# A change to a kernel

A Trainium2 kernel in raw Bass. Each change is traced through the code before it is run; then its result is given, and at the end why.

## The inputs

From the reference program:

~~~python
D_MODEL = 1024
BATCH = 1
SEQ = 512
DEPTH = 1
HEAD_DIM = 64
DSA_HEADS = 8
DSA_LATENT = 128
IDX_HEADS = 8
IDX_DIM = 32
DSA_TOPK_MAX = 256
NSA_HEADS = 8
NSA_KV_HEADS = 2
NSA_GROUP = NSA_HEADS // NSA_KV_HEADS
CMP_LEN = 32
CMP_STRIDE = 16
CMP_HIDDEN = 128
SLC_LEN = 64
SLC_TOPN = 16
WINDOW = 512
FORCE_BONUS = 1e6
Q_BLOCK = 128
D_FF = 4 * D_MODEL
RMS_EPS = 1e-6
NEG_INF = -1e30
WIDTH_A = DSA_HEADS * HEAD_DIM
WIDTH_B = NSA_HEADS * HEAD_DIM
NSA_KV_W = NSA_KV_HEADS * HEAD_DIM
COL_SIZES = (WIDTH_A, DSA_LATENT, IDX_HEADS * IDX_DIM, IDX_DIM, IDX_HEADS,
             WIDTH_B, 6 * NSA_KV_W, 3 * NSA_HEADS, 2 * D_MODEL)
D_IN = WIDTH_A + DSA_LATENT + IDX_HEADS * IDX_DIM + IDX_DIM + IDX_HEADS + WIDTH_B + 6 * NSA_KV_W + 3 * NSA_HEADS + 2 * D_MODEL
kernel_name = "hybrid_dsa_nsa_gated_block"
_drawn_inputs = setup_inputs
def setup_inputs(seed: int = 0) -> dict:
    key = jax.random.key(seed)
    ks = jax.random.split(key, 24)
    f32 = jnp.float32
    L, dh = DEPTH, HEAD_DIM
    def nrm(k, shape, scale):
        return jax.random.normal(k, shape, f32) * scale
    def gain(k, n):
        return 1.0 + 0.05 * jax.random.normal(k, (DEPTH, n), f32)
    return {
        "x": nrm(ks[0], (BATCH, SEQ, D_MODEL), 1.0),
        "g_mix": gain(ks[1], D_MODEL),
        "w_in": nrm(ks[2], (L, D_MODEL, D_IN), D_MODEL ** -0.5),
        "g_q_a": gain(ks[3], dh),
        "g_k_a": gain(ks[4], dh),
        "g_lat_a": gain(ks[5], DSA_LATENT),
        "w_uk_a": nrm(ks[6], (L, DSA_LATENT, dh), DSA_LATENT ** -0.5),
        "w_uv_a": nrm(ks[7], (L, DSA_LATENT, dh), DSA_LATENT ** -0.5),
        "g_q_b": gain(ks[8], dh),
        "g_kc_b": gain(ks[9], dh),
        "g_ks_b": gain(ks[10], dh),
        "g_kw_b": gain(ks[11], dh),
        "pe_cmp_b": nrm(ks[12], (L, CMP_LEN, dh), 0.1),
        "phi_k1_b": nrm(ks[13], (L, CMP_LEN * dh, CMP_HIDDEN), (CMP_LEN * dh) ** -0.5),
        "phi_k2_b": nrm(ks[14], (L, CMP_HIDDEN, dh), CMP_HIDDEN ** -0.5),
        "phi_v1_b": nrm(ks[15], (L, CMP_LEN * dh, CMP_HIDDEN), (CMP_LEN * dh) ** -0.5),
        "phi_v2_b": nrm(ks[16], (L, CMP_HIDDEN, dh), CMP_HIDDEN ** -0.5),
        "w_up_a": nrm(ks[17], (L, WIDTH_A, D_MODEL), WIDTH_A ** -0.5),
        "w_up_b": nrm(ks[18], (L, WIDTH_B, D_MODEL), WIDTH_B ** -0.5),
        "w_out": nrm(ks[19], (L, D_MODEL, D_MODEL), D_MODEL ** -0.5),
        "g_mlp": gain(ks[20], D_MODEL),
        "w_ff1": nrm(ks[21], (L, D_MODEL, D_FF), D_MODEL ** -0.5),
        "w_ff2": nrm(ks[22], (L, D_FF, D_MODEL), D_FF ** -0.5),
    }
def setup_inputs(seed=0):
    import zlib
    import numpy as np
    out = dict(_drawn_inputs(seed))
    spreads = {}
    factors = {'g_q_a': 5.941,
     'g_k_a': 7.701,
     'g_lat_a': 3.301,
     'g_q_b': 8.0,
     'g_kc_b': 23.464,
     'g_ks_b': 8.0,
     'g_kw_b': 8.0,
     'pe_cmp_b': 3.113}
    for name, (base, spread) in spreads.items():
        noise = np.random.default_rng([zlib.crc32(name.encode()), seed]).standard_normal(out[name].shape)
        drawn = base * np.exp(spread * noise) if base else spread * noise
        out[name] = __import__('jax').numpy.asarray(drawn.astype(out[name].dtype))
    for name, factor in factors.items():
        out[name] = (out[name] * factor).astype(out[name].dtype)
    return out
~~~

## The kernel

This version passes the check below. Parts that the changes do not touch are left out, as marked.

~~~python
from contextlib import ExitStack
import concourse.bass as bass
from concourse import mybir
F32 = mybir.dt.float32
F32R = mybir.dt.float32r
ALU = mybir.AluOpType
ACT = mybir.ActivationFunctionType
AX = mybir.AxisListType
P = 128
BANK = 512
SLC_LEN, SLC_TOPN, WINDOW, TOPK_MAX = 64, 16, 512, 256
CMP_LEN, CMP_STRIDE = 32, 16
# ... lines 13 to 22 left out
TT, KT = S // P, D // P
# ... lines 24 to 30 left out
SLOT = 1024
SLOTS = 4
AHEAD = SLOTS - 1
# ... lines 34 to 50 left out
R_GMLP, R_LAT = 0, KT
# ... lines 52 to 54 left out
NG = R_PX + CMP_LEN // 2
# ... lines 56 to 69 left out
PLAIN = 2
# ... lines 71 to 80 left out
def hybrid_layer(nc, xT, x, panels_w, gains_w, small_w, phi1_w, out):
# ... lines 82 to 88 left out
    assert max(size) == SLOT
# ... lines 90 to 93 left out
    OUT0, FF1, FF2 = first["w_out"], first["w_ff1"], first["w_ff2"]
# ... lines 95 to 108 left out
    assert p == OUT0
# ... lines 110 to 164 left out
    def fill(n, until=UP_A_ATOM, now=None):
        nonlocal next_atom
        for _ in range(min(n, until - next_atom)):
# ... lines 168 to 189 left out
            if done and (t + 1 == len(tiles) or tiles[t + 1][3] != tiles[t][3]):
                split_until(last_panel[t] + AHEAD)
# ... lines 192 to 245 left out
    assert next_split == OUT0 + AHEAD
    FF1_BANKS = 7
    B_SS = 7
    PAIRS = (NFF - PLAIN) // 2
    assert FF1 % SLOTS == 0 and FF2 % SLOTS == 0 and PLAIN == 2 and PAIRS % 2
# ... lines 251 to 278 left out
        elif kind in ("cmpS", "cmpPT", "cmpO", "kc", "kcT", "kwT", "qaT", "fac"):
# ... lines 280 to 289 left out
    for f in range(PLAIN):
        bank.use(("ff1", f), (f + KT) % FF1_BANKS)
    bank.use("ss", B_SS)
    for n in range(PAIRS):
        for i in range(4):
            bank.use(("pair", n, i), n % 2 * 4 + i)
    for b in range(8):
        bank.use(("y", b), b)
    rounded = ["ki"] + INDEX_HALVES + ["ksT", "ksT", "kaT"]
    rounded += [("qbT", tt, half) for tt in range(TT) for half in range(2) for _ in range(2)]
    rounded += [(kind, *a) for kind, *a in script if kind in ("kcT", "kwT", "qaT")
                for _ in range(1 if kind == "kcT" else 2)]
    QA_TURN = {(half, tt): n for n, (tt, half) in enumerate(QA_ORDER)}
    ROUNDED = {key: i + 1 for i, key in enumerate(rounded)}
    QUERIES = {key: n for n, key in enumerate(key for key in dict.fromkeys(rounded) if key[0] in ("qbT", "qaT"))}
    released = {}
    n_used = 0
    for c in range(len(PROJ)):
        for i in range(3):
            n_used += 1
            released[4 * c + i] = ("used", n_used)
        released[4 * c + 3] = ("full", ("proj", c, TT - 1))
    for t, tile in enumerate(tiles):
        for p in range(tile[3], last_panel[t] + 1):
            released[p] = ("full", ("tile", t))
    for i in range(KT):
        released[OUT0 + i] = ("full", ("out", i))
    for f in range(NFF):
# ... lines 318 to 324 stand in the diff
        def sem(name):
            return ctx.enter_context(nc.semaphore(name))
        psum = ctx.enter_context(nc.psum_tensor("psum", [P, 8, BANK], F32))
        base = (nc.sbuf_base + 511) // 512 * 512
        names = set()
        def place(name, shape, at, dt=F32):
            assert name not in names
            names.add(name)
            return nc.alloc_sbuf_tensor_at(name, shape, dt, offset=base + at)
        K = 1024
        stage = place("stage", [P, SLOTS, SLOT], 0)
        w_lo = place("w_lo", [P, SLOTS, SLOT], 0, F32R)
        w_hi = place("w_hi", [P, SLOTS, SLOT], 16 * K, F32R)
        hT_hi = place("hT_hi", [P, KT, S], 32 * K, F32R)
        hT_lo = place("hT_lo", [P, KT, S], 48 * K, F32R)
        small = 64 * K
        def place_small(name, shape, dt=F32):
            nonlocal small
            n = 4
            for d in shape[1:]:
                n *= d
            t = place(name, shape, small, dt)
            small += (n + 31) // 32 * 32
            return t
        ident = place_small("ident", [P, P])
        ones = place_small("ones", [P, 2], F32R)
        spare = place_small("spare", [P, 2])
        gains = place_small("gains", [P, NG])
# ... lines 353 to 387 left out
        Z = small + 4 * K
# ... lines 389 to 391 left out
        x2T = place("x2T", [P, KT, S], Z + 96 * K)
# ... lines 393 to 444 left out
        a_hi = place("a_hi", [P, SLOTS, S], Z + 112 * K, F32R)
        sq2 = place("sq2", [P, 2, S], Z + 112 * K)
        sq2_sum = place("sq2_sum", [P, S], Z + 116 * K)
        h2 = place("h2", [P, KT, S], Z + 48 * K)
# ... lines 449 to 452 left out
        s_sum = [place(f"s_sum{i}", [P, 4, SLOT // 2], Z + k * K) for i, k in enumerate((64, 112))]
        s_lo = [place(f"s_lo{i}", [P, 4, SLOT // 2], Z + k * K, F32R) for i, k in enumerate((64, 112))]
        prod1 = place("prod1", [P, S // 2], Z + 120 * K)
        ss_st = place("ss_st", [P, 2, S], Z + 118 * K, F32R)
# ... lines 457 to 459 left out
        stage_loaded = [sem(f"stage_loaded{i}") for i in range(SLOTS)]
# ... lines 461 to 511 left out
        h2_done = sem("h2_done")
# ... lines 513 to 517 left out
        s34_done = sem("s34_done")
        form_hi = sem("form_hi")
        form_lo = sem("form_lo")
# ... lines 521 to 524 left out
        ss_hi_done = sem("ss_hi_done")
        ss_lo_done = sem("ss_lo_done")
# ... lines 527 to 539 left out
        def wait_full(eng, key):
            b, n = bank[key]
            eng.wait_ge(bank_full[b], n)
            return psum[:, b, :]
# ... lines 544 to 548 left out
        def wait_released(eng, p):
            kind, what = released[p]
# ... lines 551 to 566 left out
        def wait_probT_free(eng, u):
            n = u // G
            before = n - (2, 3, 3, 4, 3, 2, 2, 2)[n % 8]
            if before >= 0:
                wait_pv(eng, before)
        def panel_part(p, part):
            n = size[p]
            if part is None:
                return slice(0, n), PARTS
            return slice(part * n // PARTS, (part + 1) * n // PARTS), 1
        def drains_probT(u):
            return "vector" if units[u][0] == DSA and u % 2 else "scalar"
        def paired_before(p):
            return 2 * PAIRS if p >= FF2 else 0
        def wait_split(eng, p):
            if p in pool_panels:
                eng.wait_ge(pool_split_done, PARTS * (p - pool_panels[0] + 1))
            else:
                others = (len(pool_panels) if p > pool_panels[-1] else 0) + paired_before(p)
                eng.wait_ge(split_done, PARTS * (p + 1 - others))
        def hi_place(p):
            return w_hi[:, HI_ORDER[p % SLOTS] if p >= FF2 else p % SLOTS, :]
        def wait_loaded(eng, p):
            eng.wait_ge(stage_loaded[p % SLOTS], 16 * (p // SLOTS))
        def pair_panels(n):
# ... lines 592 to 598 stand in the diff
        def k_place(k):
            return slice((k // 2 + k % 2 * KT // 2) * P, (k // 2 + k % 2 * KT // 2 + 1) * P)
        def out_tile(m, tt):
            return (o_b[:, tt, :, :], tt) if m else (o_a[:, tt % 2, :, :], TT + tt)
        def gate_order(t):
            _, m, i = tiles[t][:3]
            return i if m else KT + i
        gates = gate_b[:, :, :].rearrange("p t (h b) -> p t h b", b=3)
        block = ctx.enter_context(nc.Block())
        @block.sync
        def _(sp):
            def load_panel(p):
                if p >= SLOTS:
                    wait_released(sp, p - SLOTS)
                src = panels_w[start_of[p]:start_of[p] + P * size[p]].rearrange("(q n) -> q n", q=P)
                sp.dma_start(stage[:, p % SLOTS, 0:size[p]], src).then_inc(stage_loaded[p % SLOTS], 16)
            def load_xT(k):
                sp.dma_start(xT_in[:, k, :], xT[k * P:(k + 1) * P, :]).then_inc(xT_loaded[k], 16)
            half = size[0] // 2
            for k in range(KT):
                load_xT(k)
                p, part = divmod(k, 2)
                src = panels_w[start_of[p]:start_of[p] + P * size[p]].rearrange("(q n) -> q n", q=P)
                cols = slice(part * half, (part + 1) * half)
                sp.dma_start(stage[:, p, cols], src[:, cols]).then_inc(first_loaded[k], 16)
            for tt in range(TT):
                sp.dma_start(x_in[:, tt, :], x[tt * P:(tt + 1) * P, :]).then_inc(x_loaded[tt], 16)
            sp.dma_start(gains[:, :], gains_w).then_inc(gains_loaded, 16)
# ... lines 627 to 631 left out
            for p in range(8, OUT0 + SLOTS):
                load_panel(p)
            sp.wait_ge(oT_lo_done, 2 * TT)
            sp.dma_start(x2T[:, :, :], xT[:, 0:S].rearrange("(k p) t -> p k t", p=P)).then_inc(x_reloaded, 16)
            for p in range(OUT0 + SLOTS, len(panels)):
                load_panel(p)
            for i, b in enumerate(Y_ORDER):
                sp.wait_ge(y_done, i + 1)
                sp.dma_start(out[b * P:(b + 1) * P, :], x2T[:, b, :]).then_inc(stored, 16)
            sp.wait_ge(stored, 16 * 8)
        CONSTS_ALL = 3 + 1 + 2 * H + 2 + 1
        @block.gpsimd
        def _(pool):
# ... lines 645 to 703 left out
            for kind, *a in script:
# ... lines 705 to 732 left out
                elif kind == "split" and a[0] in pool_panels:
# ... lines 734 to 736 left out
                    nc.gpsimd.tensor_tensor(w_lo[:, p % SLOTS, cols], stage[:, p % SLOTS, cols],
                                            w_hi[:, p % SLOTS, cols].bitcast(F32), ALU.subtract)\
# ... lines 739 to 744 left out
            for i in range(KT):
                pool.wait_ge(x2_squared, i + 1)
                if i:
                    pool.wait_ge(x2_added, i)
                    nc.gpsimd.tensor_tensor(sq2_sum[:, :], sq2_sum[:, :], sq2[:, i % 2, :], ALU.add)\
                        .then_inc(x2_added, 1)
                else:
                    nc.gpsimd.tensor_copy(sq2_sum[:, :], sq2[:, 0, :]).then_inc(x2_added, 1)
            for n in range(PAIRS):
                (a11, a12), (a21, _), _, _ = pair_panels(n)
                p = FF1 + PLAIN + 2 * n
                wait_loaded(pool, p)
                wait_loaded(pool, p + 1)
                if n >= 2:
                    wait_full(pool, ("pair", n - 2, 3))
                if n == 1:
                    wait_full(pool, "ss")
                nc.gpsimd.tensor_tensor(s_sum[n % 2][:, 2, :], a11, a21, ALU.subtract).then_inc(s34_done, 1)
                pool.wait_ge(s12_done, 2 * n + 2)
                nc.gpsimd.tensor_tensor(s_sum[n % 2][:, 3, :], a12, s_sum[n % 2][:, 1, :], ALU.subtract)\
                    .then_inc(s34_done, 1)
        @block.scalar
        def _(se):
            link = chained(se, act_chain)
            def copy(dst, src, scale=1.0):
                return nc.scalar.activation(dst, src, ACT.Copy, scale=scale)
            def round_panel(p, part=None):
                if p < SLOTS:
                    se.wait_ge(first_loaded[PARTS * p + part], 16)
                else:
                    se.wait_ge(stage_loaded[p % SLOTS], 16 * (p // SLOTS))
                cols, count = panel_part(p, part)
                copy(hi_place(p)[:, cols], stage[:, p % SLOTS, cols]).then_inc(hi_done, count)
# ... lines 778 to 782 left out
            def drain_rows(key, dst, n, tt):
                ps = wait_full(se, key)
                drained(copy(dst, ps[:, 0:n], xrstd[:, tt:tt + 1]), key)
# ... lines 786 to 788 left out
            def drain_T(key, dst, gain=None):
                ps = wait_full(se, key)
                scale = 1.0 if gain is None else gains[:, gain:gain + 1]
                drained(copy(dst, ps[:, 0:dst.shape[1]], scale), key)
            se.wait_ge(consts, 3)
            copy(spare[:, :], ones[:, :].bitcast(F32))
            def round_x(k):
                se.wait_ge(xT_loaded[k], 16)
                copy(hT_hi[:, k, :], xT_in[:, k, 0:S], xT_in[:, k, S:S + 1]).then_inc(h_hi_done, 1)
            for k in range(KT):
# ... lines 799 to 801 left out
                else:
                    round_panel(k // 2, k % 2)
# ... lines 804 to 809 left out
            round_panel(4)
            round_panel(5)
            se.wait_ge(x_rstd, TT)
            for tt in range(TT):
                if tt:
                    ps = wait_full(se, ("proj", C_IDX, tt))[:, LAT + ID + IH:PROJ[C_IDX][1]]
                    copy(qi_dup[:, tt - 1, :, :, :], ps.rearrange("p (h d) -> p h d", h=IH)[:, :, None, :]
# ... lines 817 to 822 left out
            copy(ki_dup[:, :, :, :], ki[:, :, None, :].to_broadcast([P, TT, G, ID])).then_inc(ev["ki_dup"], 1)
            round_panel(6)
            round_panel(7)
            def round_T(key, dst, gain=None, bank_key=None):
# ... lines 827 to 831 left out
                scale = 1.0 if gain is None else gains[:, gain:gain + 1]
                copy(dst, ps, scale).then_inc(high_done, 1)
            def round_keys(key, dst, gain):
                ps = wait_full(se, key)
                for g in range(KH):
                    rows = slice(g * DH, (g + 1) * DH)
                    copy(dst[rows, g, :], ps[rows], gains[rows, gain:gain + 1]).then_inc(high_done, 1)
            def dup_keys(n, key, hi, lo):
# ... lines 840 to 842 left out
                for part in (hi, lo):
                    for g in range(KH):
                        copy(part[(1 - g) * DH:(2 - g) * DH, g, :], part[g * DH:(g + 1) * DH, g, :].bitcast(F32))\
# ... lines 846 to 854 left out
            round_panel(8)
            round_panel(9)
# ... lines 857 to 871 left out
            round_panel(10)
# ... lines 873 to 875 left out
            drained(copy(kv_a[:, :, :], ps.rearrange("p (t n) -> p t n", t=TT)), "kv_a")
            wait_drained(se, "kv_a")
            squares("ka", kv_a[:, :, 0:DH], square[:, 0:TT * DH].rearrange("p (t n) -> p t n", t=TT))
            round_panel(11)
# ... lines 880 to 882 left out
            round_panel(12)
# ... lines 884 to 886 left out
            round_panel(13)
# ... lines 888 to 894 left out
            round_panel(14)
            ps = wait_full(se, "rbc")
            drained(copy(rstd_bc[:, :], ps), "rbc")
            round_T("kaT", ka_hi[:, :], R_KA)
            round_panel(15)
            def drain_tok(key, dst, tt):
                n = dst.shape[1]
                ps = wait_full(se, key)[:, 0:n * P].rearrange("p (k t) -> p k t", k=n)
                drained(copy(dst[:, :, tt * P:(tt + 1) * P], ps), key)
            def round_q(name, tt, half, gain):
                ps = wait_full(se, (name, tt, half))[:, 0:2 * P].rearrange("p (k t) -> p k t", t=P)
                for odd in range(2):
                    rows = slice(odd * DH, (odd + 1) * DH)
                    copy(q_st[half][rows, odd::2, tt * P:(tt + 1) * P], ps[rows], gains[rows, gain:gain + 1])\
# ... lines 909 to 917 left out
            round_panel(16)
# ... lines 919 to 926 left out
            for kind, *a in script:
# ... lines 928 to 935 left out
                elif kind == "pT" and drains_probT(a[0]) == "scalar":
# ... lines 937 to 940 left out
                    drained(copy(probT_of(u), ps[:, 0:w].rearrange("p (j t) -> p j t", t=P)), ("PT", u))
                elif kind == "fac":
                    ti, = a
                    ps = wait_full(se, ("fac", ti))
                    drained(copy(fac[:, :, :], ps.rearrange("p (k t) -> p k t", k=4)), ("fac", ti))
# ... lines 946 to 955 left out
                elif kind == "oT_hi":
# ... lines 957 to 964 left out
                    copy(oT_hi[m][:, :, tt * P:(tt + 1) * P], src).then_inc(oT_hi_done, 1)
# ... lines 966 to 974 left out
                elif kind == "kcT":
                    ps = wait_full(se, ("kcT",))[:, 0:KH * CP].rearrange("p (g c) -> p g c", g=KH)
                    copy(kc_st[:, :, 0, :], ps, gains[:, R_KC:R_KC + 1]).then_inc(high_done, 1)
                elif kind == "kw_copy":
                    dup_keys(1, ("kwT",), kw_hi, kw_lo)
                elif kind == "kwT":
                    round_keys(("kwT",), kw_hi, R_KW)
                elif kind == "sigmoid":
                    m, = a
                    for i in range(KT):
                        se.wait_ge(gate_scaled, gate_order(tile_at[("gate", m, i)]) + 1)
                        gi = merge[m][i][:, :]
                        nc.scalar.activation(gi, gi, ACT.Sigmoid).then_inc(sigmoids, 1)
                elif kind == "round":
                    round_panel(*a)
                elif kind == "tile":
                    t, k = a
                    what, m, i, _, nk, _ = tiles[t]
                    if k == nk - 1 and what == "gate":
                        ps = wait_full(se, ("tile", t))
                        drained(copy(merge[m][i][:, :], ps), ("tile", t))
                    elif k == nk - 1 and what == "qa":
                        q = p_q[:, i, m * 2 * P:(m + 1) * 2 * P]
                        drain_rows(("tile", t), q, 2 * P, i)
                        wait_drained(se, ("tile", t))
                        squares(f"qa{m}{i}", q, square_late[:, 0:2 * P])
# ... lines 1001 to 1018 stand in the diff
                ps = wait_full(se, ("ff1", f))
                drained(nc.scalar.activation(act[:, f, :], ps, ACT.Relu), ("ff1", f))
                wait_drained(se, ("ff1", f))
                nc.scalar.activation(act[:, f, :], act[:, f, :], ACT.Square).then_inc(squared, 1)
            def round_act(q):
                se.wait_ge(act_done, q + 1)
# ... lines 1025 to 1046 stand in the diff
                wait_full(se, ("pair", n - 1, 3) if n else ("ff1", 1))
                copy(w_hi[:, 1, 0:SLOT // 2], stage[:, p % SLOTS, SLOT // 2:]).then_inc(form_hi, 1)
            def take_prod1(n):
                if n:
                    wait_drained(se, ("pair", n - 1, 1))
                ps = wait_full(se, ("pair", n, 0))
                copy(prod1[:, :], ps[:, 0:S // 2]).then_inc(prod1_done, 1)
            def relu_pair(n):
                wait_drained(se, ("pair", n, 3))
                u = pair_out(n, slice(0, 4))
                nc.scalar.activation(u, u, ACT.Relu).then_inc(pair_relu, 1)
            def square_pair(n):
# ... lines 1059 to 1071 stand in the diff
                    relu_pair(n - 1)
                else:
                    square_u(1)
                take_prod1(n)
                if n + 1 < PAIRS:
                    round_first(n + 1)
                else:
                    round_panel(FF2)
                if n:
                    square_pair(n - 1)
                if n + 1 < PAIRS:
                    round_s12(n + 1)
                    round_s34(n + 1)
                else:
                    round_act(0)
                    wait_full(se, ("pair", n, 2))
                    round_panel(FF2 + 1)
                    round_act(1)
                    se.wait_ge(s4_used, n + 1)
                    round_panel(FF2 + 2)
                    round_act(2)
            relu_pair(PAIRS - 1)
            square_pair(PAIRS - 1)
            for q in range(AHEAD, NFF):
                if FF2 + q < len(panels):
                    round_panel(FF2 + q)
                round_act(q)
        @block.vector
        def _(ve):
            link = chained(ve, dve_chain)
            tt_op = nc.vector.tensor_tensor
            def split_panel(p, part=None):
                cols, count = panel_part(p, part)
                first = PARTS * (p - paired_before(p))
                ve.wait_ge(hi_done, first + (PARTS if part is None else part + 1))
                tt_op(w_lo[:, p % SLOTS, cols], stage[:, p % SLOTS, cols], hi_place(p)[:, cols].bitcast(F32),
                      ALU.subtract)\
                    .then_inc(split_done, count)
# ... lines 1110 to 1121 left out
            def split_x(k):
                ve.wait_ge(h_hi_done, k + 1)
                nc.vector.scalar_tensor_tensor(out=hT_lo[:, k, :], in0=xT_in[:, k, 0:S],
                                               scalar=xT_in[:, k, S:S + 1],
                                               in1=hT_hi[:, k, :].bitcast(F32), op0=ALU.mult, op1=ALU.subtract)\
# ... lines 1127 to 1129 left out
            nc.vector.tensor_copy(w_hi[:, 0, first_part], stage[:, 0, first_part]).then_inc(hi_done, 1)
            for k in range(KT):
                split_x(k)
                split_panel(k // 2, k % 2)
            split_panel(4)
            split_panel(5)
# ... lines 1136 to 1141 left out
            split_panel(6)
            split_panel(7)
            def low_T(key, hi, dst, gain=None, bank_key=None, rows=slice(0, P)):
# ... lines 1145 to 1151 left out
                if gain is None:
                    return tt_op(dst, ps, hi.bitcast(F32), ALU.subtract)
                return nc.vector.scalar_tensor_tensor(out=dst, in0=ps, scalar=gains[rows, gain:gain + 1],
                                                      in1=hi.bitcast(F32), op0=ALU.mult, op1=ALU.subtract)
# ... lines 1156 to 1164 left out
            def low_keys(key, hi, dst, gain):
                ps = wait_full(ve, key)
                ve.wait_ge(high_done, ROUNDED[key])
                for g in range(KH):
                    rows = slice(g * DH, (g + 1) * DH)
                    ins = nc.vector.scalar_tensor_tensor(out=dst[rows, g, :], in0=ps[rows], scalar=gains[rows, gain:gain + 1],
                                                         in1=hi[rows, g, :].bitcast(F32), op0=ALU.mult, op1=ALU.subtract)
# ... lines 1172 to 1181 left out
            split_panel(8)
            split_panel(9)
# ... lines 1184 to 1186 left out
            def add_unit(u):
# ... lines 1188 to 1193 left out
                else:
                    ve.wait_ge(index_added, u)
                    ins = nc.vector.scalar_tensor_tensor(out=dst, in0=relu[:, u % RELUS, 0:w], scalar=wi[:, tt, h:h + 1],
# ... lines 1197 to 1200 left out
            split_panel(10)
# ... lines 1202 to 1205 left out
            split_panel(11)
# ... lines 1207 to 1209 left out
            split_panel(12)
# ... lines 1211 to 1216 left out
            split_panel(13)
            for t, g in [(t, g) for t in range(2) for g in range(KH)]:
                src = slice(g * DH, (g + 1) * DH)
                ps = wait_full(ve, ("cmpT", t))[src].rearrange("p (c j a) -> p c j a", j=8, a=2)
                for par in range(2):
                    rows = slice(par * DH, (par + 1) * DH)
                    for v in range(2):
                        col = (R_PE if par == g else R_PX) + 8 * v
                        ins = tt_op(cmp_in[rows, t, v, g, :].rearrange("p (c j) -> p c j", j=8), ps[:, :, :, par],
                                    gains[src, None, col:col + 8].to_broadcast([DH, S // 16, 8]), ALU.add)
# ... lines 1227 to 1232 left out
            split_panel(14)
# ... lines 1234 to 1239 left out
            split_panel(15)
            def low_q(name, tt, half, gain):
# ... lines 1242 to 1244 left out
                for odd in range(2):
                    rows, other = slice(odd * DH, (odd + 1) * DH), slice((1 - odd) * DH, (2 - odd) * DH)
                    q = q_st[half][:, odd::2, tt * P:(tt + 1) * P]
                    ins = nc.vector.scalar_tensor_tensor(out=q[other], in0=ps[rows], scalar=gains[rows, gain:gain + 1],
                                                         in1=q[rows].bitcast(F32), op0=ALU.mult, op1=ALU.subtract)
# ... lines 1250 to 1264 left out
            split_panel(16)
# ... lines 1266 to 1274 left out
            def split_merged(i):
                ve.wait_ge(m_hi_done, i + 1)
                tt_op(mT_lo[i][:, :], merge[0][i][:, :], mT_hi[:, i, :].bitcast(F32), ALU.subtract).then_inc(m_lo_done, 1)
            cs3 = cmp_sum[:, :].rearrange("p (t h) -> p t h", h=H)
            ve.wait_ge(score_masked, TT - 1)
            for kind, *a in script:
# ... lines 1281 to 1338 left out
                elif kind == "kc_low":
                    ps = wait_full(ve, ("kcT",))[:, 0:KH * CP].rearrange("p (g c) -> p g c", g=KH)
                    ve.wait_ge(high_done, ROUNDED[("kcT",)])
                    drained(nc.vector.scalar_tensor_tensor(out=kc_st[:, :, 1, :], in0=ps, scalar=gains[:, R_KC:R_KC + 1],
                                                           in1=kc_st[:, :, 0, :].bitcast(F32), op0=ALU.mult,
                                                           op1=ALU.subtract), ("kcT",))
# ... lines 1345 to 1352 left out
                elif kind == "cmp_soft":
# ... lines 1354 to 1363 left out
                    tt_op(e, e, m[:, :, None].to_broadcast([P, H, CP]), ALU.subtract).then_inc(cmp_soft_in, 1)
# ... lines 1365 to 1401 left out
                elif kind == "oT_low":
# ... lines 1403 to 1406 left out
                    tt_op(oT_lo[m][:, :, tok], src, oT_hi[m][:, :, tok].bitcast(F32), ALU.subtract)\
                        .then_inc(oT_lo_done, 1)
                elif kind == "split" and a[0] not in pool_panels:
                    split_panel(*a)
                elif kind == "mix":
                    t, = a
                    _, m, i = tiles[t][:3]
                    gi = merge[m][i][:, :]
                    ps = wait_full(ve, ("tile", t))
                    ve.wait_ge(sigmoids, i + 1 if m else KT + i + 1)
                    drained(tt_op(gi, gi, ps, ALU.mult), ("tile", t))
                    wait_drained(ve, ("tile", t))
                    if m == 0:
                        tt_op(gi, gi, merge[1][i][:, :], ALU.add).then_inc(mixed, 1)
                        if i:
                            split_merged(i - 1)
            split_merged(KT - 1)
            def sum_t(i):
                ve.wait_ge(h2_done, 2 * i + 2)
                t, flat = t_sum[i], h2[:, 2 * i:2 * i + 2, :]
                tt_op(t[:, 0::2, :], flat[:, :, S // 2:], flat[:, 0, :].rearrange("p (a t) -> p a t", a=2), ALU.subtract)\
                    .then_inc(t_chain, 1)
                ve.wait_ge(t_chain, 2 * i + 1)
                tt_op(t[:, 1, :], flat[:, 1, S // 2:], t[:, 0, :], ALU.subtract).then_inc(t_chain, 1)
                ve.wait_ge(t_chain, 2 * i + 2)
                tt_op(t[:, 3, :], flat[:, 1, 0:S // 2], t[:, 1, :], ALU.subtract).then_inc(t_summed, 1)
            def low_t(i):
# ... lines 1434 to 1455 stand in the diff
            def split_act(q):
                ve.wait_ge(a_hi_done, q + 1)
                tt_op(a_lo[:, q, :], act[:, q, :], a_hi[:, q % SLOTS, :].bitcast(F32), ALU.subtract)\
                    .then_inc(a_lo_done, 1)
            first, second = slice(0, S // 2), slice(S // 2, S)
            def sum_s12(n):
                (a11, _), (a21, a22), _, _ = pair_panels(n)
                p = FF1 + PLAIN + 2 * n
                wait_loaded(ve, p)
                wait_loaded(ve, p + 1)
                s = s_sum[n % 2]
# ... lines 1467 to 1480 stand in the diff
                      ALU.subtract).then_inc(form_lo, 1)
            def low_last(n):
                ve.wait_ge(form_hi, 4 * n + 4)
                _, (_, a22), _, (_, a22_lo) = pair_panels(n)
                tt_op(a22_lo, a22, w_hi[:, 1, 0:SLOT // 2].bitcast(F32), ALU.subtract).then_inc(form_lo, 1)
            def sum_12(n):
                ps = wait_full(ve, ("pair", n, 0))
                ve.wait_ge(prod1_done, n + 1)
                drained(tt_op(pair_out(n, slice(0, 1)), prod1[:, :], ps[:, second], ALU.add), ("pair", n, 0))
            def sum_67(n):
                ps = wait_full(ve, ("pair", n, 1))
                link(tt_op(pair_out(n, slice(1, 2)), prod1[:, :], ps[:, first], ALU.add))
                drained(tt_op(pair_out(n, slice(2, 3)), pair_out(n, slice(1, 2)), ps[:, second], ALU.add),
                        ("pair", n, 1))
            def sum_5(n):
                ps = wait_full(ve, ("pair", n, 2))
                wait_drained(ve, ("pair", n, 1))
                f = PLAIN + 2 * n
                src = pair_out(n, slice(1, 3)).rearrange("p (a t) -> p a t", a=2)
                drained(tt_op(act[:, f:f + 2, second], src, ps[:, None, first].to_broadcast([P, 2, S // 2]), ALU.add),
                        ("pair", n, 2))
            def sum_34(n):
                ps = wait_full(ve, ("pair", n, 3))
# ... lines 1504 to 1516 stand in the diff
                    sum_34(n - 1)
                low_last(n)
                sum_12(n)
                if n + 1 < PAIRS:
                    sum_s12(n + 1)
                sum_67(n)
                if n + 1 < PAIRS:
                    low_first(n + 1)
                else:
                    split_panel(FF2)
                    scale_act(0)
                sum_5(n)
                if n == 0:
                    ps = wait_full(ve, "ss")
                    drained(nc.vector.tensor_scalar(rstd_bc[:, :], ps, 1.0 / D, EPS, ALU.mult, ALU.add), "ss")
                    wait_drained(ve, "ss")
                elif n <= TT:
                    r = rstd_bc[:, (n - 1) * P:n * P]
                    link(nc.vector.reciprocal(r, r))
                if n + 1 < PAIRS:
                    low_s(n + 1, 0)
                    low_s(n + 1, 1)
                else:
                    scale_act(1)
                    split_act(0)
                    split_panel(FF2 + 1)
                    scale_act(2)
                    split_act(1)
                    split_panel(FF2 + 2)
                    split_act(2)
            sum_34(PAIRS - 1)
            for q in range(AHEAD, NFF):
                scale_act(q)
                if q > AHEAD:
                    split_act(q - 1)
                if FF2 + q < len(panels):
                    split_panel(FF2 + q)
            split_act(NFF - 1)
            for b in Y_ORDER:
                ps = wait_full(ve, ("y", b))
                tt_op(x2T[:, b, :], x2T[:, b, :], ps, ALU.add).then_inc(y_done, 1)
        @block.tensor
        def _(te):
# ... lines 1560 to 1565 left out
            def full(ins, key):
# ... lines 1567 to 1571 left out
            def transposes(key, blocks):
# ... lines 1573 to 1576 left out
                full(last, key)
            def index_unit(u):
# ... lines 1579 to 1581 left out
                full(mm(dst[:, 0:w], qi_st[:, h, (tt - 1) * P:tt * P], ki_st[:, 0:w], start=True, stop=True),
                     ("index", u))
            def first_k_tiles(n):
                dst = [open_bank(("proj", 0, tt))[:, 0:n] for tt in range(TT)]
                toks = [slice(tt * P, (tt + 1) * P) for tt in range(TT)]
                for k in range(2):
# ... lines 1588 to 1590 left out
                    for tt in range(TT):
                        mm(dst[tt], hT_hi[:, k, toks[tt]], w_hi[:, 0, cols], start=k == 0, stop=False)
                    te.wait_ge(h_lo_done, k + 1)
                    for tt in range(TT):
                        mm(dst[tt], hT_lo[:, k, toks[tt]], w_hi[:, 0, cols], start=False, stop=False)
                    te.wait_ge(split_done, k + 1)
                    for tt in range(TT):
                        last = mm(dst[tt], hT_hi[:, k, toks[tt]], w_lo[:, 0, cols], start=False, stop=False)
                return last
            def proj(c, i, first_unit=None, tts=range(TT)):
                p, n = 4 * c + i, PROJ[c][1]
                slot = p % SLOTS
# ... lines 1603 to 1610 left out
                for kk, tt in turns:
# ... lines 1612 to 1617 left out
                    last = product(dst[:, 0:n], hT_hi[:, k, tok], hT_lo[:, k, tok], w_hi[:, slot, cols],
                                   w_lo[:, slot, cols], start=k == 0, stop=k == KT - 1)
                    if k == KT - 1:
                        full(last, ("proj", c, tt))
# ... lines 1622 to 1657 left out
            full(last, "kv_a")
# ... lines 1659 to 1684 left out
            full(last, "hidden")
# ... lines 1686 to 1707 left out
            for kind, *a in script:
                if kind == "qk":
# ... lines 1710 to 1719 left out
                    if tt == 0:
                        k0 = 0 if br == DSA else h // G * S
                        full(mm(open_bank(("S", s))[:, 0:2 * P].rearrange("p (a t) -> p a t", a=2), q,
# ... lines 1723 to 1727 left out
                    full(mm(dst, q, k_lo, start=False, stop=True), ("S", s))
# ... lines 1729 to 1732 left out
                elif kind == "pv":
# ... lines 1734 to 1752 left out
                    if half:
                        full(last, ("O", n // 2))
# ... lines 1755 to 1760 left out
                elif kind == "kc":
# ... lines 1762 to 1768 left out
                    full(last, ("kc",))
# ... lines 1770 to 1781 left out
                elif kind == "cmpS":
# ... lines 1783 to 1790 left out
                    full(last, ("cmpS", tt))
# ... lines 1792 to 1796 left out
                elif kind == "cmpO":
# ... lines 1798 to 1805 left out
                    full(last, ("cmpO", tt))
                elif kind == "tile":
# ... lines 1808 to 1812 left out
                    if what == "qa":
                        n = 2 * P
                        tok = slice(i * P, (i + 1) * P)
                        for kk in (2 * k, 2 * k + 1):
# ... lines 1817 to 1819 left out
                            last = product(dst[:, 0:n], hT_hi[:, kk, tok], hT_lo[:, kk, tok],
                                           w_hi[:, q % SLOTS, cols], w_lo[:, q % SLOTS, cols],
                                           start=kk == 0, stop=kk == KT - 1)
                    else:
# ... lines 1824 to 1827 left out
                        last = product(dst, w_hi[:, p % SLOTS, cols], w_lo[:, p % SLOTS, cols], b_hi[:, k, :],
                                       b_lo[:, k, :], start=k == 0, stop=k == nk - 1)
                    if k == nk - 1:
                        full(last, ("tile", t))
# ... lines 1832 to 1834 left out
            for i, k0 in in_turns(KT):
                slot = (OUT0 + i) % SLOTS
                if k0 == 0:
                    wait_split(te, OUT0 + i)
                dst = open_bank(("out", i)) if k0 == 0 else psum[:, bank[("out", i)][0], :]
                for k in range(k0, k0 + KT // 2):
# ... lines 1841 to 1843 left out
                    last = product(dst, w_hi[:, slot, cols], w_lo[:, slot, cols], mT_hi[:, k, :], mT_lo[k][:, :],
                                   start=k == 0, stop=k == KT - 1)
                if k0:
                    full(last, ("out", i))
            def plain_part(f, k0):
                p = FF1 + f
                if k0 == 0:
                    wait_split(te, p)
                dst = open_bank(("ff1", f)) if k0 == 0 else psum[:, bank[("ff1", f)][0], :]
                for k in range(k0, k0 + KT // 2):
                    cols = k_place(k)
                    if f == 0:
                        te.wait_ge(h_lo_done, KT + k + 1)
                    last = product(dst, hi_place(p)[:, cols], w_lo[:, p % SLOTS, cols], hT_hi[:, k, :], hT_lo[:, k, :],
                                   start=k == 0, stop=k == KT - 1)
                if k0:
                    full(last, ("ff1", f))
            for f, k0 in in_turns(PLAIN):
                plain_part(f, k0)
                if f == 1 and k0:
                    te.wait_ge(ss_lo_done, 1)
                    dst = open_bank("ss")
                    for i in range(2):
                        last = mm(dst, ones[:, 0:1].to_broadcast([P, P]), ss_st[:, i, :], start=i == 0, stop=i == 1)
                    full(last, "ss")
            first, second = slice(0, S // 2), slice(S // 2, S)
            def block_product(dst, a_h, a_l, b_h, b_l):
                for k in range(KT // 2):
                    cols = slice(k * P, (k + 1) * P)
                    last = product(dst, a_h[:, cols], a_l[:, cols], b_h[k], b_l[k], start=k == 0,
                                   stop=k == KT // 2 - 1)
                return last
            def tokens(odd, tok):
                return [[h[:, 2 * k + odd, tok] for k in range(KT // 2)] for h in (hT_hi, hT_lo)]
# ... lines 1878 to 1884 stand in the diff
                block_product(dst[:, first], block[0], a11_lo, *tokens(0, first))
                full(block_product(dst[:, second], block[1], a12_lo, *tokens(1, first)),
                     ("pair", n, 0))
                te.wait_ge(t_lo_done, 4)
                te.wait_ge(form_lo, 4 * n + 2)
                dst = open_bank(("pair", n, 1))
                block_product(dst[:, first], block[3], s[:, 1, :], *t[1])
                te.wait_ge(form_lo, 4 * n + 3)
                full(block_product(dst[:, second], block[4], s[:, 2, :], *t[2]), ("pair", n, 1))
                dst = open_bank(("pair", n, 2))
                full(block_product(dst[:, first], block[2], s[:, 0, :], *t[0]), ("pair", n, 2))
                dst = open_bank(("pair", n, 3))
                block_product(dst[:, first], block[5], s[:, 3, :], *tokens(1, second))\
                    .then_inc(s4_used, 1)
                te.wait_ge(form_lo, 4 * n + 4)
                full(block_product(dst[:, second], block[6], a22_lo, *t[3]), ("pair", n, 3))
            for q in range(NFF):
                slot = (FF2 + q) % SLOTS
                wait_split(te, FF2 + q)
                te.wait_ge(a_lo_done, q + 1)
                for b in Y_ORDER:
                    dst = open_bank(("y", b)) if q == 0 else psum[:, b, :]
                    cols = slice(b * P, (b + 1) * P)
                    last = product(dst, hi_place(FF2 + q)[:, cols], w_lo[:, slot, cols], a_hi[:, q % SLOTS, :],
                                   a_lo[:, q, :], start=q == 0, stop=q == NFF - 1)
                    if q == NFF - 1:
                        full(last, ("y", b))
                if q < NFF - 1:
                    last.then_inc(panel_used, 1)
def kernel(**inputs):
# ... lines 1915 to 1931 left out
    gains = np.concatenate([w["g_mlp"][0].reshape(KT, P).T, w["g_lat_a"][0][:, None]]
# ... lines 1933 to 1937 left out
    arrays = {"in_xT": xT, "in_x": w["x"][0], "in_panels": np.concatenate(blocks), "in_gains": gains,
# ... lines 1939 to 1947 left out
~~~

## The check

Each version is built for the chip and then run in the instruction-level simulator with its race detector on. The run must end, and the outputs must be finite and agree with the reference within bounds. A version can fail by a data race, a semaphore race, a deadlock, NaN or inf, wrong values, a read of memory that it has not written, or a refusal by the build. The simulator fills memory that was never written with NaN and refuses most reads of bytes that still belong to an earlier tile.

## Change 1, to the kernel above

~~~diff
--- before.py
+++ after.py
@@ -318,7 +318,7 @@
         if f < PLAIN:
             released[FF1 + f] = ("full", ("ff1", f))
         else:
-            released[FF1 + f] = ("full", ("pair", (f - PLAIN) // 2, 3 * (f % 2)))
+            released[FF1 + f] = ("full", ("pair", (f - PLAIN) // 2, 1 + 2 * (f % 2)))
         released[FF2 + f] = ("used", n_used + f + 1)
     USED_FF2 = n_used
     with ExitStack() as ctx:
@@ -592,7 +592,7 @@
             p = FF1 + PLAIN + 2 * n
             return [[t[:, (p + i) % SLOTS, j * SLOT // 2:(j + 1) * SLOT // 2] for j in range(2)]
                     for t in (stage, w_lo) for i in range(2)]
-        HI_ORDER = [0, 2, 3, 1]
+        HI_ORDER = [2, 3, 0, 1]
         def pair_out(n, quarters):
             f = PLAIN + 2 * n
             return act[:, f:f + 2, :].rearrange("p f t -> p (f t)")[:, quarters.start * S // 2:quarters.stop * S // 2]
@@ -1001,18 +1001,25 @@
                     elif k == nk - 1 and m == 0:
                         se.wait_ge(mixed, i + 1)
                         copy(mT_hi[:, i, :], merge[0][i][:, :]).then_inc(m_hi_done, 1)
+            def round_first(n):
+                p = FF1 + PLAIN + 2 * n
+                wait_loaded(se, p)
+                wait_full(se, ("pair", n - 1, 0) if n else ("out", KT - 2))
+                copy(w_hi[:, 2, :], stage[:, p % SLOTS, :]).then_inc(form_hi, 1)
             def round_t(i):
                 se.wait_ge(t_summed, i + 1)
                 copy(t_hi[i][:, :, :], t_sum[i][:, :, :]).then_inc(t_hi_done, 1)
             for i in range(KT):
+                if i < KT - 1:
+                    round_panel(OUT0 + AHEAD + i)
+                else:
+                    round_first(0)
                 wait_drained(se, ("out", i))
                 copy(hT_hi[:, i, :], x2T[:, i, :], gains[:, R_GMLP + i:R_GMLP + i + 1]).then_inc(h_hi_done, 1)
+                copy(h2[:, i, :], x2T[:, i, :], gains[:, R_GMLP + i:R_GMLP + i + 1]).then_inc(h2_done, 1)
                 if i >= 2:
                     se.wait_ge(x2_added, i - 1)
                 nc.scalar.activation(sq2[:, i % 2, :], x2T[:, i, :], ACT.Square).then_inc(x2_squared, 1)
-                if i < KT - 1:
-                    round_panel(OUT0 + AHEAD + i)
-                copy(h2[:, i, :], x2T[:, i, :], gains[:, R_GMLP + i:R_GMLP + i + 1]).then_inc(h2_done, 1)
                 if i and i % 2 == 0:
                     round_t(i // 2 - 1)
             def square_u(f):
@@ -1025,22 +1032,17 @@
                 if q >= SLOTS:
                     wait_released(se, FF2 + q - SLOTS)
                 copy(a_hi[:, q % SLOTS, :], act[:, q, :]).then_inc(a_hi_done, 1)
-            def round_first(n):
-                p = FF1 + PLAIN + 2 * n
-                wait_loaded(se, p)
-                wait_full(se, ("pair", n - 1, 0) if n else ("ff1", 0))
-                copy(w_hi[:, 0, :], stage[:, p % SLOTS, :]).then_inc(form_hi, 1)
             def round_s12(n):
-                wait_full(se, ("pair", n - 1, 2) if n else ("out", KT - 2))
+                wait_full(se, ("pair", n - 1, 2) if n else ("out", KT - 1))
                 se.wait_ge(s12_done, 2 * n + 2)
-                copy(w_hi[:, 2, :], s_sum[n % 2][:, 0:2, :].rearrange("p a n -> p (a n)")).then_inc(form_hi, 1)
+                copy(w_hi[:, 3, :], s_sum[n % 2][:, 0:2, :].rearrange("p a n -> p (a n)")).then_inc(form_hi, 1)
             def round_s34(n):
                 if n:
                     se.wait_ge(s4_used, n)
                 else:
-                    wait_full(se, ("out", KT - 1))
+                    wait_full(se, ("ff1", 0))
                 se.wait_ge(s34_done, 2 * n + 2)
-                copy(w_hi[:, 3, :], s_sum[n % 2][:, 2:4, :].rearrange("p a n -> p (a n)")).then_inc(form_hi, 1)
+                copy(w_hi[:, 0, :], s_sum[n % 2][:, 2:4, :].rearrange("p a n -> p (a n)")).then_inc(form_hi, 1)
             def round_last(n):
                 p = FF1 + PLAIN + 2 * n + 1
                 wait_loaded(se, p)
@@ -1059,13 +1061,12 @@
                 se.wait_ge(pair_relu, n + 1)
                 u = pair_out(n, slice(0, 4))
                 nc.scalar.activation(u, u, ACT.Square).then_inc(squared, 2)
+            round_t(3)
+            round_s12(0)
             se.wait_ge(x2_added, KT)
             copy(ss_st[:, 0, :], sq2_sum[:, :]).then_inc(ss_hi_done, 1)
-            round_t(3)
-            round_s12(0)
+            round_s34(0)
             square_u(0)
-            round_first(0)
-            round_s34(0)
             for n in range(PAIRS):
                 round_last(n)
                 if n:
@@ -1434,22 +1435,29 @@
                 ve.wait_ge(t_hi_done, i + 1)
                 tt_op(t_lo[i][:, :, :], t_sum[i][:, :, :], t_hi[i][:, :, :].bitcast(F32), ALU.subtract)\
                     .then_inc(t_lo_done, 1)
+            def low_first(n):
+                ve.wait_ge(form_hi, 4 * n + 1)
+                p = FF1 + PLAIN + 2 * n
+                tt_op(w_lo[:, p % SLOTS, :], stage[:, p % SLOTS, :], w_hi[:, 2, :].bitcast(F32), ALU.subtract)\
+                    .then_inc(form_lo, 1)
             ve.wait_ge(x_reloaded, 16)
             for i in range(KT):
+                if i < KT - 1:
+                    split_panel(OUT0 + AHEAD + i)
+                else:
+                    low_first(0)
                 ps = wait_full(ve, ("out", i))
                 drained(tt_op(x2T[:, i, :], x2T[:, i, :], ps, ALU.add), ("out", i))
-                if i < KT - 1:
-                    split_panel(OUT0 + AHEAD + i)
+                if i and i % 2 == 0:
+                    sum_t(i // 2 - 1)
+                elif i >= 3:
+                    low_t((i - 3) // 2)
                 wait_drained(ve, ("out", i))
                 ve.wait_ge(h_hi_done, KT + i + 1)
                 nc.vector.scalar_tensor_tensor(out=hT_lo[:, i, :], in0=x2T[:, i, :],
                                                scalar=gains[:, R_GMLP + i:R_GMLP + i + 1],
                                                in1=hT_hi[:, i, :].bitcast(F32), op0=ALU.mult, op1=ALU.subtract)\
                     .then_inc(h_lo_done, 1)
-                if i and i % 2 == 0:
-                    sum_t(i // 2 - 1)
-                elif i >= 3:
-                    low_t((i - 3) // 2)
             def scale_act(q):
                 ve.wait_ge(squared, q + 1)
                 tt_op(act[:, q, :], act[:, q, :], rstd_bc[:, :], ALU.mult).then_inc(act_done, 1)
@@ -1467,14 +1475,8 @@
                 tt_op(s[:, 0, :], a21, a22, ALU.add).then_inc(s12_done, 1)
                 ve.wait_ge(s12_done, 2 * n + 1)
                 tt_op(s[:, 1, :], s[:, 0, :], a11, ALU.subtract).then_inc(s12_done, 1)
-            def low_first(n):
-                ve.wait_ge(s34_done, 2 * n + 2)
-                ve.wait_ge(form_hi, 4 * n + (1 if n else 2))
-                p = FF1 + PLAIN + 2 * n
-                tt_op(w_lo[:, p % SLOTS, :], stage[:, p % SLOTS, :], w_hi[:, 0, :].bitcast(F32), ALU.subtract)\
-                    .then_inc(form_lo, 1)
             def low_s(n, i):
-                ve.wait_ge(form_hi, 4 * n + (2 + i if n or i else 1))
+                ve.wait_ge(form_hi, 4 * n + 2 + i)
                 two = slice(2 * i, 2 * i + 2)
                 tt_op(s_lo[n % 2][:, two, :].rearrange("p a n -> p (a n)"),
                       s_sum[n % 2][:, two, :].rearrange("p a n -> p (a n)"), w_hi[:, 2 + i, :].bitcast(F32),
@@ -1504,13 +1506,12 @@
                 wait_drained(ve, ("pair", n, 2))
                 u = pair_out(n, slice(1, 3))
                 drained(tt_op(u, u, ps, ALU.add), ("pair", n, 3))
-            ve.wait_ge(ss_hi_done, 1)
-            tt_op(ss_st[:, 1, :], sq2_sum[:, :], ss_st[:, 0, :].bitcast(F32), ALU.subtract).then_inc(ss_lo_done, 1)
             sum_t(3)
             sum_s12(0)
             low_t(3)
-            low_first(0)
             low_s(0, 0)
+            ve.wait_ge(ss_hi_done, 1)
+            tt_op(ss_st[:, 1, :], sq2_sum[:, :], ss_st[:, 0, :].bitcast(F32), ALU.subtract).then_inc(ss_lo_done, 1)
             low_s(0, 1)
             for n in range(PAIRS):
                 if n:
@@ -1878,7 +1879,7 @@
             t = [[[part[k][:, i, :] for k in range(KT // 2)] for part in (t_hi, t_lo)] for i in range(4)]
             for n in range(PAIRS):
                 _, _, (a11_lo, a12_lo), (_, a22_lo) = pair_panels(n)
-                block = [w_hi[:, i // 2, i % 2 * SLOT // 2:(i % 2 + 1) * SLOT // 2] for i in (0, 1, 4, 5, 6, 7, 2)]
+                block = [w_hi[:, i // 2, i % 2 * SLOT // 2:(i % 2 + 1) * SLOT // 2] for i in (4, 5, 6, 7, 0, 1, 2)]
                 s = s_lo[n % 2]
                 te.wait_ge(form_lo, 4 * n + 1)
                 dst = open_bank(("pair", n, 0))
~~~

### Trace

1. Hunks in order.
 - `released`: an even FF1 panel's stage slot is released at `("pair", n, 1)` instead of `("pair", n, 0)`; the odd stays at 3.
 - `HI_ORDER` becomes `[2, 3, 0, 1]`: `w_hi` slots for FF2.
 - ScalarE, out loop: `round_first` is moved up and writes `w_hi[:, 2, :]`. `round_first(0)` runs at i = 7, `round_panel` comes first in the body, and the `h2` copy is earlier.
 - ScalarE: `round_s12` writes slot 3, `round_s34` slot 0, with new waits for n = 0.
 - ScalarE prologue: `round_t(3)`, `round_s12(0)`, `ss_st`, `round_s34(0)`, `square_u(0)`.
 - VectorE: `low_first` is moved up and loses `s34_done`; `low_first(0)` runs at i = 7; `split_panel`, `sum_t` and `low_t` move.
 - VectorE: `low_s` waits for `form_hi` 4n + 2 + i; the `ss_st` low part moves after `low_s(0, 0)`.
 - TensorE: `block` indices become `(4, 5, 6, 7, 0, 1, 2)`.

2. Slots of the high parts. `FF1 % SLOTS == 0` and KT = 8, so OUT0 is a multiple of 4 as well and out panel i sits in slot i % 4. Out 6 is in slot 2 and out 7 in slot 3; ff1 0 is in slot 0 and ff1 1 in slot 1. `round_first(0)` waits for `("out", KT - 2)` before slot 2, `round_s12(0)` for out 7 before slot 3, `round_s34(0)` for `("ff1", 0)` before slot 0, and `round_last(0)` for `("ff1", 1)` before slot 1. Each overwrite at n = 0 follows TensorE's last use of its slot.

3. TensorE's view. `w_hi[:, i // 2, ...]` with 4, 5 is slot 2 (a11, a12), with 6, 7 slot 3 (s1, s2), with 0, 1 slot 0 (s3, s4), with 2 slot 1's first half (a22). This agrees with the writers. For FF2, panel FF2 goes to slot 2 after `take_prod1` has seen `("pair", n, 0)`, FF2+1 to slot 3 after `("pair", n, 2)`, and FF2+2 to slot 0 after `s4_used`. Those agree too.

4. Does `low_s` follow the new slots? Its operand is a context line: `w_hi[:, 2 + i, :].bitcast(F32)`. With i = 0 it reads slot 2, which now holds the rounded a11 | a12, while the high part of s1 | s2 is in slot 3. With i = 1 it reads slot 3, the high part of s1 | s2, while s3 | s4 is in slot 0. So `s_lo` becomes s12 − a11a12_hi and s34 − s12_hi, quantities of full size instead of small remainders. TensorE adds `s[:, 0, :]` and its fellows to the products, so every pair gets large finite errors.

5. Can that stray read of slot 2 race with `round_first(n + 1)`? At n = 0, ScalarE first waits for `("pair", 0, 0)`; before it TensorE waited for `ss_lo_done`, incremented by a VectorE instruction after `low_s(0, 0)`. The Trainium skill's page on PSUM calls the VectorE queue strict FIFO, and the VectorE page says a next op normally waits for the pipe to empty. For n ≥ 1 `relu_pair(n - 1)` waits for the drain in `sum_34(n - 1)`, later on that queue than `low_s(n, ·)`. No clear race here; the fault of step 4 remains one of values.

6. `low_first` and its removed wait. `stage = place("stage", [P, SLOTS, SLOT], 0)` and `w_lo = place("w_lo", [P, SLOTS, SLOT], 0, F32R)` have the same offset: 4 × 1024 × 4 = 16 KiB per partition, byte for byte. The subtraction `w_lo[:, p % SLOTS, :] = stage[...] - w_hi[:, 2, :]` therefore destroys the raw a11 and a12. The raw values are also read by `sum_s12` (a11) on VectorE and by GpSimd: `a11 - a21`, then `a12 - s_sum[..][:, 1, :]`. The removed line `ve.wait_ge(s34_done, 2 * n + 2)` held the overwrite until both GpSimd reads had finished.

7. Trip n = 0. `low_first(0)` now runs at i = 7, ahead of `sum_s12(0)`. Slot (FF1 + 2) % 4 = 2 is overwritten with a low part, then `tt_op(s[:, 1, :], s[:, 0, :], a11, ALU.subtract)` reads that low part as a11. GpSimd's reads come after the overwrite too: it waits for `x2_squared` 8, whose last increment follows ScalarE's wait for out 7's drain, and that drain is behind `low_first(0)` on VectorE. So here the order is fixed but the values are wrong: s2, s3 and s4 of the first pair lose a11 or a12.

8. Trip n = 1, p = FF1 + 4, slot 0. VectorE in trip 0 runs `sum_12(0)`, `sum_s12(1)` (s12_done reaches 4), `sum_67(0)`, `low_first(1)`. The last waits only for `form_hi` 5, the increment of `round_first(1)`. ScalarE reaches that after `take_prod1(0)`; its waits are the load and `("pair", 0, 0)`, neither behind GpSimd's trip 1.
 GpSimd in trip 1 waits for the loads and `"ss"`, reads a11 (s34_done 3), waits for s12_done 4 and reads a12 in slot 0 (s34_done 4).

9. Does anything else order those reads before the write of slot 0? `sum_67(0)` waits for `("pair", 0, 1)`, which needs `form_lo` 3, hence `low_s(0, 1)` and `s34_done` 2: only trip 0. `s34_done` 4 is awaited by `round_s34(1)` alone, issued on ScalarE after `round_first(1)`. No path leads from GpSimd's trip 1 to `low_first(1)`, nor the other way. GpSimd's a12 read becomes ready after `sum_s12(1)`, while VectorE goes on to the overwrite. The new `released` entry, pair 1, does protect against the DMA, since pair 1 needs `form_lo` 4n + 3; it says nothing about VectorE's own overwrite. The same gap recurs for n = 2 onwards.

10. Remaining places. Counts: `form_hi` goes first, s12, s34, last on ScalarE and `form_lo` likewise on VectorE, so 4n + 2 + i is the right count. `round_panel(OUT0 + 3 + i)` ahead of out i's drain rests on `stage_loaded`, whose load waited for out i − 1. `sum_t(i // 2 - 1)` awaits `h2_done` = i, reached in trip i − 1.

11. Deadlock? `round_s12(0)` needs s12_done 2, from `sum_s12(0)`, which needs only loads (released by out 6 and out 7) and `sum_t(3)`. `low_s(0, 0)` needs form_hi 2; ScalarE then gives ss_hi without needing `ss_lo_done`. `round_s34(0)` needs ff1 0 from TensorE, which precedes the ss matmul. The prologue proceeds. `ss_st` and `prod1` share bytes at Z + 120K, but `prod1` is written after pair (0, 0), behind the ss matmul on TensorE.

12. Weighing. Two value faults are certain: `low_s` subtracts the wrong slots, and pair 0 loses raw a11 and a12. They would show only when outputs are compared. Before that, in pair 1, GpSimd's reads of stage slot 0 and VectorE's write of the aliased `w_lo` slot 0 are ordered by nothing, and the race detector should meet this during the run. The forecast is a data race, with wrong values as the fallback.

Verdict before the run: it fails with a data race (chance of passing: 2 in 100).

### Result

The version read memory that it had not written, or went out of bounds.

~~~text
RuntimeError: Attempt to read data for sbuf tensor stage_49 (id: 6) accessed memory that's potentially conflicting with
  - w_lo_50 (line 333, 
~~~

## Trying a fix

Steps 6 and 7: `low_first(0)` turns slot 2 of `stage` (`stage_49`) into `w_lo` (`w_lo_50`) before its raw readers. The message is cut after `(line 333,`. The s34 wait must return before every overwrite (steps 8, 9); step 4's `w_hi` slots need mending.

~~~diff
--- before.py
+++ after.py
@@ -1437,4 +1437,5 @@
                     .then_inc(t_lo_done, 1)
             def low_first(n):
+                ve.wait_ge(s34_done, 2 * n + 2)
                 ve.wait_ge(form_hi, 4 * n + 1)
                 p = FF1 + PLAIN + 2 * n
@@ -1445,6 +1446,4 @@
                 if i < KT - 1:
                     split_panel(OUT0 + AHEAD + i)
-                else:
-                    low_first(0)
                 ps = wait_full(ve, ("out", i))
                 drained(tt_op(x2T[:, i, :], x2T[:, i, :], ps, ALU.add), ("out", i))
@@ -1480,5 +1479,5 @@
                 two = slice(2 * i, 2 * i + 2)
                 tt_op(s_lo[n % 2][:, two, :].rearrange("p a n -> p (a n)"),
-                      s_sum[n % 2][:, two, :].rearrange("p a n -> p (a n)"), w_hi[:, 2 + i, :].bitcast(F32),
+                      s_sum[n % 2][:, two, :].rearrange("p a n -> p (a n)"), w_hi[:, (3 + i) % SLOTS, :].bitcast(F32),
                       ALU.subtract).then_inc(form_lo, 1)
             def low_last(n):
@@ -1510,4 +1509,5 @@
             sum_s12(0)
             low_t(3)
+            low_first(0)
             low_s(0, 0)
             ve.wait_ge(ss_hi_done, 1)
~~~

`low_first(0)` now follows `sum_s12(0)`, and every `low_first` waits for both GpSimd reads, which also precede `low_s` overwriting `s_sum`. The `form_lo` order stays first, s12, s34, last, and `low_s` reads slots 3 and 0. GpSimd needs only `s12_done` 2, loads and its squares, so no cycle appears. The risk left is aliasing in unprinted placements under the earlier `sum_t` and `h2` work. Chance of passing: 88 in 100.

The patched version passed the check.

The run confirms that restoring the order and the slots of `low_s` passes the check; the patched version was not run on a chip. The patch cures the fault. It gives up the early `low_first(0)` and keeps the early `round_first(0)` and the new slots. The patched `low_s` slots were not tested alone, so that hunk is not proven by itself. The forecast's doubt about unprinted placements guessed at left-out lines.

## Why change 1 failed

The deciding rule comes from the stated check: most reads of bytes that a write under another tensor's name has taken over are refused. Before the change, `low_first(0)` came after `sum_s12(0)`, and `ve.wait_ge(s34_done, 2 * n + 2)` held it until both GpSimd reads had finished.

A chip would be harmed too (not run): the low parts of a11 and a12 would stand in for them, so s2, s3 and s4 of the first pair would be wrong.

The trace in hindsight. Step 7 found the cause and its fixed order, but called it only a fault of values. Step 12 then assumed of such faults: "They would show only when outputs are compared". For the overwrite of step 7 that is false: the reads use the name `stage`, so the stated check refuses trip 0 before pair 1 begins.

Step 12 also set the possible race of steps 8 and 9 above an event that step 7 shows on every schedule. The run did not reach that race, though the missing `s34_done` wait does leave it open.

The trace passed over one more reader that the removed wait protected. `s_lo` and `s_sum` share their offsets, so `low_s(n, 0)` overwrites `s_sum[n % 2][:, 1, :]`, which GpSimd's second subtraction reads. `form_hi` does not order the two; in the patched version the wait in `low_first(n)`, issued earlier on VectorE, does.

The fault of step 4 is real by the code, though the failing run did not get to show it. The patched version reads slots 3 and 0 there.

To carry over. When a write through one of two tensors placed on the same bytes is moved earlier, list every later read under the other name; most reads that follow the write on every schedule, with no new write under the read's own name in between (such as the reload of a stage slot), are refused by this checker before any value comparison.
